# A change to a kernel

A Trainium2 kernel in raw Bass. Each change is traced through the code before it is run; then its result is given, and at the end why.

## The inputs

From the reference program:

~~~python
D_MODEL = 1024
BATCH = 1
SEQ = 512
DEPTH = 1
D_MIX = 2 * D_MODEL
D_CONV = D_MIX // 2
D_LRU = D_MIX - D_CONV
CONV_GROUPS = 8
LRU_HEADS = 8
LRU_HEAD_DIM = D_LRU // LRU_HEADS
CONV_KERNEL = 31
SHORT_CONV = 4
LRU_C = 8.0
D_IN = 3 * D_CONV + 2 * D_LRU
EPS = 1e-6
N_META = 16
GRID_W = 64
Q_BLOCK = 128
ROPE_THETA = 10000.0
MLA_HEADS = 4
Q_LORA = 256
KV_LORA = 128
NOPE_DIM = 128
ROPE_DIM = 64
V_DIM = 128
QK_DIM = NOPE_DIM + ROPE_DIM
GQA_HEADS = 4
GQA_KV_HEADS = 2
GQA_DIM = 128
AXIAL_HALF = GQA_DIM // 2
MLA_WIDTH = MLA_HEADS * V_DIM
GQA_WIDTH = GQA_HEADS * GQA_DIM
MIX_WIDTH = MLA_WIDTH + GQA_WIDTH
IN_SPLITS = (Q_LORA, KV_LORA, ROPE_DIM, GQA_HEADS * GQA_DIM, GQA_KV_HEADS * GQA_DIM, GQA_KV_HEADS * GQA_DIM)
IN_COLS = sum(IN_SPLITS)
IN_OFFSETS = tuple(int(o) for o in np.cumsum(IN_SPLITS)[:-1])
N_EXPERTS = 32
TOP_K = 4
D_FF = D_MODEL
SWIGLU_LIMIT = 7.0
SWIGLU_ALPHA = 1.702
RMS_EPS = 1e-6
LN_EPS = 1e-5
DEEPNORM_ALPHA = (2.0 * DEPTH) ** 0.25
def setup_inputs(seed=0):
    out = dict(first_inputs(seed))
    for name, value in second_inputs(seed + 1).items():
        if name != "x":
            out[name + "_2"] = value
    return out
def setup_inputs(seed=0):
    import zlib
    import numpy as np
    out = dict(_drawn_inputs(seed))
    spreads = {}
    factors = {'dw_b': 4.444,
     'cln_b': 6.888,
     'pw2_b': 3.803,
     'br': 8.0,
     'bi': 4.67,
     'g_q_a_2': 4.67,
     'g_q_gqa_2': 5.606,
     'g_k_gqa_2': 5.089,
     'b_router_2': 3.538,
     'b_gate_up_2': 8.0,
     'b_down_2': 6.41,
     'ln2_b_2': 2.853}
    for name, (base, spread) in spreads.items():
        noise = np.random.default_rng([zlib.crc32(name.encode()), seed]).standard_normal(out[name].shape)
        drawn = base * np.exp(spread * noise) if base else spread * noise
        out[name] = __import__('jax').numpy.asarray(drawn.astype(out[name].dtype))
    for name, factor in factors.items():
        out[name] = (out[name] * factor).astype(out[name].dtype)
    return out
~~~

## The kernel

This version passes the check below. Parts that the changes do not touch are left out, as marked.

~~~python
from contextlib import ExitStack
import math
import concourse.bass as bass
from concourse import mybir
F32 = mybir.dt.float32
F32R = mybir.dt.float32r
I32 = mybir.dt.int32
U32 = mybir.dt.uint32
ALU = mybir.AluOpType
ACT = mybir.ActivationFunctionType
AX = mybir.AxisListType
P = 128
D = 1024
KD = D // P
T = 512
TC = T // P
META = 16
L = T + META
LC = TC + 1
TAPS = 31
STAPS = 4
EPS_RMS = 1e-6
EPS_LN1 = 1e-6
EPS_LN2 = 1e-5
ALPHA = 2.0 ** 0.25
E = 32
TOPK = 4
HM = 4
NOPE, ROPE = 128, 64
# ... lines 30 to 57 left out
T_OUT = T_PW2 + N_PW2
T_IN2 = T_OUT + N_OUT
# ... lines 60 to 68 left out
class Steps:
    def __init__(self, eng, sem):
        self.eng, self.sem, self.n = eng, sem, 0
    def go(self, ins):
        self.n += 1
        ins.then_inc(self.sem, 1)
    def wait(self):
        self.eng.wait_ge(self.sem, self.n)
    def link(self, ins):
        self.go(ins)
        self.wait()
def program(nc, a, out, h1_dram, y_dram):
    with ExitStack() as ctx:
        sems = {}
        def sig(name):
            if name not in sems:
                sems[name] = ctx.enter_context(nc.semaphore(name))
            return sems[name]
        def sb(name, shape, dt=F32):
            return ctx.enter_context(nc.sbuf_tensor(name, shape, dt))
        ps = ctx.enter_context(nc.psum_tensor("ps", [P, 8, 512], F32))
# ... lines 90 to 92 left out
        qk_rows = sb("qk_rows", [P, 2 * P + E])
# ... lines 94 to 101 left out
        def ch(name, k=0, n=1):
            o = CHAN[name][0] + k
            return chan[:, o:o + n]
        def cst(name, lo=0, hi=None, p=P):
            o, n = CONST[name]
            return const[0:p, o + lo:o + (n if hi is None else hi)]
        class Area:
            def __init__(self, at=0):
                self.at = at
            def take(self, *shape):
                n = math.prod(shape)
                assert self.at + n <= ARENA, (self.at, n)
                v = arena[:, self.at:self.at + n]
                self.at += n
                if len(shape) == 2:
                    v = v.rearrange("p (a b) -> p a b", b=shape[1])
                if len(shape) == 3:
                    v = v.rearrange("p (a b c) -> p a b c", b=shape[1], c=shape[2])
                return v
        m1 = Area()
# ... lines 122 to 132 left out
        gate1 = m1.take(D)
        mod_row = lru.rearrange("p a b -> p (a b)")
        rep = m1.take(2, T)
        assert m1.at - 4 * D >= 0
        rows1 = Area(m1.at - 2 * T - D - 3 * D).take(3, D)
        scs = Area(KD * T).take(KD, T)
        x2 = Area(0).take(TC, D)
        m2 = Area(0)
        qnT = m2.take(HM, T)
        rtmp = m2.take(2, 384)
        tab = m2.take(LC, 192)
        assert m2.at <= KD * T
        m2 = Area(KD * T)
        qanT = m2.take(2, T)
        kvanT = m2.take(L)
        krT = m2.take(L)
        qpT = m2.take(2, T)
# ... lines 150 to 153 left out
        after_h = m2.at
        hT2 = m2.take(KD, L)
        at_z = m2.at
        zA = m2.take(LC, 448)
        zB = m2.take(TC, 512)
        zC = m2.take(LC, 512)
        knT = m2.take(HM, L)
        qgT = m2.take(4, T)
        kgT = m2.take(2, L)
        rot = m2.take(6 * P)
        pe_rot = m2.take(4 * ROPE + P)
        m2 = Area(at_z)
# ... lines 166 to 171 stand in the diff
        h1T = hT2
        m3 = Area(0)
        xe = m3.take(D)
        ysb = m3.take(D)
# ... lines 176 to 181 left out
        assert m3.at <= AT_H - KD * E
# ... lines 183 to 219 left out
        x2_ss, x2_ln, x2_rstd = (col(n, TC) for n in ("x2_ss", "x2_ln", "x2_rstd"))
        emb_mean, emb_var, emb_ln, emb_rstd = (col(n, LC) for n in ("emb_mean", "emb_var", "emb_ln", "emb_rstd"))
        bn_part = col("bn_part", 12 * LC).rearrange("p (t s) -> p t s", t=LC)
        bn_mv = col("bn_mv", 2 * LC).rearrange("p (t s) -> p t s", t=LC)
        z_ss, z_ln = col("z_ss", 9 * LC), col("z_ln", 9 * LC)
# ... lines 225 to 231 left out
        idx_2 = sb("idx_2", [P, 1], I32)
        idx_s = sb("idx_s", [P, 1], I32)
        eint = sb("eint", [1, ITEMS], I32)
# ... lines 235 to 240 stand in the diff
        def wait_tile(eng, n):
            eng.wait_ge(tile_ready[n % RING1], 16 * (n // RING1 + 1))
        def tile(n):
            return ring[:, n % RING1, :]
        def last_use(n):
# ... lines 246 to 253 left out
            if n < T_IN2:
                return sig("out_used"), n - T_OUT + 1
            if n < T_Q:
                return sig("z_ready"), (LC, LC + TC, 2 * LC + TC)[(n - T_IN2) // 2]
            if n == T_Q:
                return sig("qp_ps"), TC
# ... lines 260 to 265 stand in the diff
            if c in BY_POOL:
                return sig("lo_pool"), i * len(BY_POOL) + (BY_POOL.index(c) + 1)
            return sig("lo_ready"), i * (CHUNKS - len(BY_POOL)) + len([x for x in range(c + 1) if x not in BY_POOL])
        def low_chunk(tt, i, c):
            return tt(split[:, c % SPLITS, 1, :], chunk(c), split[:, c % SPLITS, 0, :], ALU.subtract).then_inc(low_ready(0, c)[0], 1)
        def both_rows(tt, e):
            ident = cst("ident", 0, 2 * E, 2 * E)
            return tt(eo[:], ident[:, bass.ds(e, 1)].to_broadcast([2 * E, P]), ident[:, bass.ds(e + E, 1)].to_broadcast([2 * E, P]),
# ... lines 274 to 284 left out
        def _(sp):
            sp.dma_start(chan[:], a["chan"]).then_inc(sig("chan_in"), 16)
            sp.dma_start(const[:], a["const"]).then_inc(sig("const_in"), 16)
            def load(n, dst, src):
                if n >= RING1:
                    sp.wait_ge(*last_use(n - RING1))
                sp.dma_start(dst, src).then_inc(tile_ready[n % RING1], 16)
# ... lines 292 to 305 left out
            for n in range(N_IN2):
                g, kk = n // 2, n % 2
                lo, w = ((0, 448), (448, 512), (960, 512))[g]
# ... lines 309 to 316 left out
            def expert_tile(j, e):
                x = ring[:, j % SLOTS, :] if j % SLOTS < RING1 else ext[:, j % SLOTS - RING1, :]
                if j < 8:
                    half, g = j // 4, j % 4
                    src = a["w_gate_up_2"][bass.ds(e, 1), g * 256:(g + 1) * 256, half * D:(half + 1) * D]
                else:
                    src = a["w_down_2"][bass.ds(e, 1), (j - 8) * 256:(j - 7) * 256, :]
                sp.dma_start(x.rearrange("p (k n) -> p k n", k=2), src.rearrange("o (k p) n -> p (o k) n", p=P)).then_inc(tile_ready[j % SLOTS], 16)
# ... lines 325 to 348 left out
            for t in range(TC):
                sp.wait_ge(sig("out_ready"), t + 1)
                sp.dma_start(out[t * P:(t + 1) * P, :], h1[:, t, :]).then_inc(sig("out_written"), 16)
            sp.wait_ge(sig("out_written"), 16 * TC)
        @block.gpsimd
        def _(pool):
# ... lines 355 to 357 left out
            pool.dma_start(rows1.rearrange("p a b -> p (a b)"),
                           a["rows"][:, ROWS["final_g"]:ROWS["final_g"] + 3 * D].partition_broadcast(P)).then_inc(sig("rows1_in"), 16)
            pool.wait_ge(sig("u_ready"), 2 * N_IN)
# ... lines 361 to 366 stand in the diff
            pool.dma_start(tab[:, 0:TC, :], a["tab"][0:T, :].rearrange("(t p) n -> p t n", p=P)).then_inc(sig("tab_in"), 16)
            pool.dma_start(tab[0:META, TC, :], a["tab"][T:L, :]).then_inc(sig("tab_in"), 16)
            load_rows(qk_rows[:], "g_qk", 2 * P + E, sig("rows2_in"))
# ... lines 370 to 376 left out
            for t in range(TC):
                pool.wait_ge(sig("h1_ready"), t + 1)
                pool.dma_start(h1_dram[t * P:(t + 1) * P, :], h1[:, t, :]).then_inc(sig("h1_stored"), 16)
# ... lines 380 to 422 left out
        def _(pe):
            mm = nc.tensor.matmul
# ... lines 425 to 439 left out
            def channel_var(pe):
                for k in range(KD):
                    pe.wait_ge(sig("vsq"), k + 1)
                    nc.tensor.matmul(ps[:, 5, :], cst("mean"), rep[:, k % 2, :], start=(k == 0), stop=(k == KD - 1)).then_inc(sig("vsq_summed"), 1)
            def attention(pe):
                mm = nc.tensor.matmul
# ... lines 446 to 468 left out
                def weigh(u):
# ... lines 470 to 473 left out
                    for c in range(LC):
                        r = rows_of(c)
                        if hh < HM:
                            val = vm[0:r, c, hh * P:(hh + 1) * P]
                        else:
# ... lines 479 to 485 stand in the diff
                for u in range(len(UNITS)):
                    turn(u)
                    if u + 2 < len(UNITS):
                        scores(u + 2)
                    weigh(u)
            def item_index(first=False):
                for c in range(TC):
                    i = mm(ps[:, 4, 0:2], oh[:, c, :], dcur[:, c, :], start=(c == 0), stop=(c == TC - 1))
                    if first and c == 0:
# ... lines 495 to 629 left out
            pe.wait_ge(sig("gate1"), 2)
            for n in range(N_OUT):
# ... lines 632 to 634 left out
                for kk in range(4):
                    k = 4 * g + kk
                    src = scs[:, k, :] if k < KD else ylru[:, k - KD, :]
                    for t in range(TC):
# ... lines 639 to 649 stand in the diff
                for k in range(KD):
                    i = nc.tensor.transpose(ps[:, b + k // 4, (k % 4) * P:(k % 4) * P + r], h[0:r, t, k * P:(k + 1) * P],
# ... lines 652 to 729 stand in the diff
                pe.wait_ge(sig("o_norm"), 2 * (t + 1))
                if t >= 1:
                    pe.wait_ge(sig("oT"), 8 * t)
                for k in range(KD):
                    i = nc.tensor.transpose(ps[:, k // 4, (k % 4) * P:(k % 4 + 1) * P], o_tok[:, t, k * P:(k + 1) * P], IDENT)
# ... lines 735 to 764 left out
        def _(act):
# ... lines 766 to 771 left out
            act.dma_start(gate1[:], a["rows"][:, ROWS["gate_b"]:ROWS["gate_b"] + D].partition_broadcast(P)).then_inc(sig("gateb_in"), 16)
            act.wait_ge(sig("chan_in"), 16)
            A(c_sig, ch("c", 0, 8), ACT.Sigmoid).then_inc(sig("c_sig"), 1)
# ... lines 775 to 786 left out
            A(mod_row[0:1, 0:D], ps[0:1, 0:2, :].rearrange("p a b -> p (a b)"), ACT.Copy).then_inc(sig("mod_row"), 1)
            def lru_act(j):
# ... lines 789 to 795 left out
                A(r, ps[:, b, :], ACT.Sigmoid, bias=ch("br", j)).then_inc(sig("gates_taken"), 1)
                A(ig, ps[:, b + 1, :], ACT.Sigmoid, bias=ch("bi", j)).then_inc(sig("gates_taken"), 1)
                act.wait_ge(sig("gates_taken"), 2 * j + 2)
                st.go(A(s, r, ACT.Tanh, scale=rate[:, j:j + 1]))
                A(al, r, ACT.Exp, scale=nrate[:, j:j + 1]).then_inc(sig("a_ready"), 1)
                st.wait()
                act.wait_ge(sig("a_ready"), j + 1)
                st.link(A(r, s, ACT.Ln, bias=cst("tiny")))
                A(s, s, ACT.Ln, bias=ONE).then_inc(sig("logs"), 1)
                act.wait_ge(sig("logd"), j + 1)
                A(r, r, ACT.Exp, scale=0.5, bias=cst("hln2")).then_inc(sig("mult"), 1)
# ... lines 807 to 818 left out
            for k in range(KD):
# ... lines 820 to 822 left out
                A(rep[:, k % 2, :], vc[:, k, :], ACT.Square).then_inc(sig("vsq"), 1)
            act.wait_ge(sig("vsq_summed"), KD)
            st.link(A(rep[:, 0, :], ps[:, 5, :], ACT.Ln, bias=cst("eps6")))
            A(rep[:, 1, :], rep[:, 0, :], ACT.Exp, scale=-0.5).then_inc(sig("rstd"), 1)
            act.wait_ge(sig("u_taken"), N_IN)
            for k in range(KD):
                act.wait_ge(sig("vscaled"), k + 1)
# ... lines 830 to 892 stand in the diff
                act.wait_ge(sig("nmax"), u + 1)
                if u >= 2:
                    act.wait_ge(sig("probT_ps"), u - 1)
                A(pr[:, u % 2, :], ps[:, 2 * (u % 2):2 * (u % 2) + 2, :].rearrange("p a b -> p (a b)")[:, 0:L], ACT.Exp,
                  bias=nmaxs[:, u:u + 1], scale=scale, accum_out=psums[:, u:u + 1]).then_inc(sig("prob"), 1)
            def turned(u):
# ... lines 899 to 901 left out
                A(pT[:, u % 2, 0:T], ps[:, 4, :], ACT.Copy).then_inc(sig("probT"), 1)
                A(pT[0:META, u % 2, T:LC * P], ps[0:META, 5, 0:P], ACT.Copy).then_inc(sig("probT"), 1)
# ... lines 904 to 913 left out
            A(o_rstd, o_ln, ACT.Exp, scale=-0.5).then_inc(sig("o_rstd"), 1)
            for t in range(TC):
                act.wait_ge(sig("oT_ps"), t + 1)
                for k in range(KD):
                    A(oT[:, k, t * P:(t + 1) * P], ps[:, k // 4, (k % 4) * P:(k % 4 + 1) * P], ACT.Copy, scale=ch("g_o", k)).then_inc(sig("oT"), 1)
            act.wait_ge(sig("ln1_var"), 1)
            st.link(A(ln_ln, ln_var, ACT.Ln, bias=cst("eps5")))
            A(ln_rstd, ln_ln, ACT.Exp, scale=-0.5).then_inc(sig("ln1_rstd"), 1)
            for t in range(TC):
                act.wait_ge(sig("h1T_ps"), t + 1)
                for q in range(2):
                    A(h1T[:, 4 * q:4 * q + 4, t * P:(t + 1) * P], ps[:, q, :].rearrange("p (k n) -> p k n", k=4), ACT.Copy).then_inc(sig("h1T"), 1)
            for t in range(TC):
                act.wait_ge(sig("best"), 1)
                A(gates[:, t, :], v8[:, t, 0:TOPK], ACT.Exp, bias=nv0[:, t:t + 1], accum_out=gsum[:, t:t + 1]).then_inc(sig("gate_exp"), 1)
            act.wait_ge(sig("lists_ps"), 3)
            A(gT[0:E, :], ps[0:E, 4, :], ACT.Copy).then_inc(sig("gT"), 1)
            act.wait_ge(sig("bgu_in"), 32)
            A(bgu[:], bgu_raw[0:2 * E, :], ACT.Copy).then_inc(sig("bgu_hi"), 1)
            def high(x, q, bank, signal):
                A(x[:, 0, 4 * q:4 * q + 4, :], ps[:, bank, :].rearrange("p (k n) -> p k n", k=4), ACT.Copy).then_inc(signal, 1)
# ... lines 935 to 981 left out
        def _(dve):
# ... lines 983 to 1020 left out
            def conv_taps(count):
                for _ in range(count):
# ... lines 1023 to 1026 left out
                    src = v[:, j, q:q + T]
# ... lines 1028 to 1049 left out
            for n in range(N_IN):
# ... lines 1051 to 1056 left out
                elif n < 16:
# ... lines 1058 to 1062 left out
                    st.wait()
                    dve.wait_ge(sig("u_taken"), n + 1)
                    x_ = xs[:, j % 2, :]
                    if j == 0:
                        st.wait()
# ... lines 1068 to 1077 left out
                else:
# ... lines 1079 to 1085 left out
                    st.wait()
                if n == 18:
                    dve.wait_ge(sig("mean_ps"), 1)
                    for k in range(KD):
                        V.tensor_tensor(vc[:, k, :], vc[:, k, :], ps[:, 4, :], ALU.subtract).then_inc(sig("vcent"), 1)
            dve.wait_ge(sig("rstd"), 2)
            for k in range(KD):
                V.scalar_tensor_tensor(vc[:, k, :], vc[:, k, :], ch("cln_g", k), rep[:, 1, :], ALU.mult, ALU.mult).then_inc(sig("vscaled"), 1)
            for k in range(KD):
                dve.wait_ge(sig("v_sig"), k + 1)
                V.scalar_tensor_tensor(vc[:, k, :], vc[:, k, :], ch("cln_b", k), sgt[:, k % 2, :], ALU.add, ALU.mult).then_inc(sig("vln"), 1)
            dve.wait_ge(sig("gateb_in"), 16)
            dve.wait_ge(sig("gate_used"), N_GATE)
            for q in range(2):
                V.scalar_tensor_tensor(gate1[:, q * 512:(q + 1) * 512], ps[:, 6 + q, :], 1.0, gate1[:, q * 512:(q + 1) * 512],
                                       ALU.add, ALU.add).then_inc(sig("gate1"), 1)
            for m in range(KD):
                dve.wait_ge(sig("pw2_ready"), m + 1)
# ... lines 1104 to 1165 stand in the diff
                st.go(V.tensor_tensor(t1, x1, cos, ALU.mult))
                st.link(V.tensor_tensor(t2, x2_, sin, ALU.mult))
                st.link(V.tensor_tensor(dst1, t1, t2, ALU.subtract))
                st.go(V.tensor_tensor(t1, x1, sin, ALU.mult))
                st.link(V.tensor_tensor(t2, x2_, cos, ALU.mult))
                i = V.tensor_tensor(dst2, t1, t2, ALU.add)
                if signal is None:
# ... lines 1173 to 1182 stand in the diff
                c1, s1 = tab[0:r, t, 0:32], tab[0:r, t, 32:64]
# ... lines 1184 to 1222 stand in the diff
                dve.wait_ge(sig("scores_ps"), u + 1)
                st.link(V.tensor_reduce(nmaxs[:, u:u + 1], ps[:, 2 * (u % 2):2 * (u % 2) + 2, :].rearrange("p a b -> p (a b)")[:, 0:L],
                                        AX.X, ALU.max))
                V.tensor_scalar(nmaxs[:, u:u + 1], nmaxs[:, u:u + 1], -scale, None, ALU.mult).then_inc(sig("nmax"), 1)
# ... lines 1227 to 1244 left out
            for half in range(2):
                c_ = slice(half * 512, (half + 1) * 512)
                dve.wait_ge(sig("o_used"), 2 * (half + 1))
                for t in range(TC):
                    V.scalar_tensor_tensor(h1[:, t, c_], h[:, t, c_], ALPHA, ps[:, 4 * half + t, :], ALU.mult, ALU.add).then_inc(sig("mix_taken"), 1)
# ... lines 1250 to 1258 stand in the diff
            i.then_inc(sig("ln1_var"), 1)
            dve.wait_ge(sig("ln1_rstd"), 1)
            dve.wait_ge(sig("ln1_rows_in"), 32)
            for t in range(TC):
                st.link(V.tensor_scalar(h1[:, t, :], h1[:, t, :], bn_mv[:, t, 0:1], ln_rstd[:, t:t + 1], ALU.subtract, ALU.mult))
                st.link(V.tensor_tensor(h1[:, t, :], h1[:, t, :], ln_rows[:, 0, :], ALU.mult))
                V.tensor_tensor(h1[:, t, :], h1[:, t, :], ln_rows[:, 1, :], ALU.add).then_inc(sig("h1_ready"), 1)
            dve.wait_ge(sig("logits_ps"), 1)
            st.link(V.tensor_tensor(logit, ps[:, 2, 0:TC * E].rearrange("p (t e) -> p t e", t=TC),
                                    qk_rows[:, 2 * P:2 * P + E].rearrange("p (o e) -> p o e", o=1).to_broadcast([P, TC, E]), ALU.add))
# ... lines 1269 to 1271 left out
            st.wait()
# ... lines 1273 to 1280 left out
            V.tensor_reduce(routed, over_k(mk), AX.X, ALU.add).then_inc(sig("masks"), 1)
# ... lines 1282 to 1287 left out
            V.tensor_reduce(gmat, over_k(mkt), AX.X, ALU.add).then_inc(sig("masks"), 1)
# ... lines 1289 to 1294 left out
            st.wait()
# ... lines 1296 to 1324 left out
                def link(self, ins):
                    self.n += 1
                    ins.then_inc(sig("item_step"), 1)
                    dve.wait_ge(sig("item_step"), self.i * self.per + (self.before + self.n))
# ... lines 1329 to 1497 left out
~~~

## The check

Each version is built for the chip and then run in the instruction-level simulator with its race detector on. The run must end, and the outputs must be finite and agree with the reference within bounds. A version can fail by a data race, a semaphore race, a deadlock, NaN or inf, wrong values, a read of memory that it has not written, or a refusal by the build. The simulator fills memory that was never written with NaN and refuses most reads of bytes that still belong to an earlier tile.

## Change 1, to the kernel above

~~~diff
--- before.py
+++ after.py
@@ -166,6 +166,7 @@
         vm = m2.take(LC, 512)
         pT = m2.take(2, LC * P)
         junk = Area(at_z).take(D)
+        qrot = Area(at_z + 5 * 512).take(TC, 256)
         o_tok = Area(after_h).take(TC, D)
         oT = Area(0).take(KD, T)
         h1 = h
@@ -235,6 +236,7 @@
         nint = sb("nint", [1, 1], I32)
         def rows_of(t):
             return P if t < TC else META
+        BANK_QN = [4 + (2 * LC + TC - 4 + j) % 4 for j in range(HM)]
         ONE = cst("one")
         IDENT = cst("ident")
         tile_ready = [sig(f"tile{s}_ready") for s in range(SLOTS)]
@@ -260,6 +262,8 @@
             if n == T_KV:
                 return sig("vm_ps"), LC
             return sig("o_used"), n - T_O + 1
+        Z_UNITS = [(g, t) for g in range(3) for t in range(LC) if (g, t) != (1, TC)]
+        AT_A, AT_B, AT_C, AT_QP = 0, LC, LC + TC, 2 * LC + TC
         UNITS = [(hh, qt) for hh in range(8) for qt in range(TC)]
         loads_before = [len([n for n in range(N_PHASE1) if n % RING1 == s_]) if s_ < RING1 else 0 for s_ in range(SLOTS)]
         def low_ready(i, c):
@@ -361,6 +365,12 @@
             pool.dma_start(x2[:], a["x"].rearrange("(t p) d -> p t d", p=P)).then_inc(sig("xtok_in"), 16)
             pool.wait_ge(sig("out_used"), N_OUT)
             pool.dma_start(h[0:META, TC, :], a["meta_tokens_2"][:, :]).then_inc(sig("meta_in"), 16)
+            for t in range(LC):
+                r = rows_of(t)
+                pool.wait_ge(sig("h_scaled"), t + 1)
+                if t == 0:
+                    pool.wait_ge(sig("rows1_in"), 16)
+                nc.gpsimd.tensor_tensor(h[0:r, t, :], h[0:r, t, :], rows1[0:r, 2, :], ALU.add).then_inc(sig("h_ready"), 1)
             def load_rows(dst, name, n, signal):
                 pool.dma_start(dst, a["rows"][:, ROWS[name]:ROWS[name] + n].partition_broadcast(P)).then_inc(signal, 16)
             pool.wait_ge(sig("h_ready"), LC)
@@ -479,7 +489,7 @@
                             val = zC[0:r, c, 256 + (hh - HM) // 2 * P:256 + ((hh - HM) // 2 + 1) * P]
                         i = mm(ps[:, 6 + u % 2, 0:P], pT[0:r, u % 2, c * P:(c + 1) * P], val, start=(c == 0), stop=(c == LC - 1))
                     i.then_inc(sig("o_ps"), 1)
-                pe.wait_ge(sig("kn"), HM + 1)
+                pe.wait_ge(sig("qkn"), 2 * HM + 1)
                 pe.wait_ge(sig("qpT"), TC)
                 scores(0)
                 scores(1)
@@ -639,11 +649,11 @@
                         i = mm(ps[:, 4 * half + t, :], src[:, t * P:(t + 1) * P], w[:, kk, :],
                                start=(k == 0), stop=(k == 2 * KD - 1))
                 i.then_inc(sig("out_used"), 1)
-            for t in range(LC):
+            def turn_h(t):
                 r = rows_of(t)
                 b = 2 * (t % 2)
-                if t < 2:
-                    pe.wait_ge(sig("x2"), 2 * TC)
+                if t == 0:
+                    pe.wait_ge(sig("x2"), TC)
                 pe.wait_ge(sig("h_ready"), t + 1)
                 if t >= 2:
                     pe.wait_ge(sig("hT2"), 2 * (t - 1))
@@ -652,78 +662,100 @@
                                             cst("ident", 0, r, r))
                     if k % 4 == 3:
                         i.then_inc(sig("hT2_ps"), 1)
-            unit = 0
-            for g in range(3):
+            def z_unit(unit):
+                g, t = Z_UNITS[unit]
                 wd = (448, 512, 512)[g]
-                for t in range(LC):
-                    if g == 1 and t == TC:
-                        continue
-                    r = rows_of(t)
-                    b = 4 + unit % 4
-                    if unit >= 4:
-                        pe.wait_ge(sig("z"), unit - 3)
-                    for k in range(KD):
-                        if t == 0 and k % 4 == 0:
-                            wait_tile(pe, T_IN2 + 2 * g + k // 4)
-                        if unit == 0 and k == 0:
-                            pe.wait_ge(sig("hT2"), 2 * LC)
-                        w = tile(T_IN2 + 2 * g + k // 4)[:, 0:4 * wd].rearrange("p (k n) -> p k n", k=4)
-                        i = mm(ps[0:r, b, 0:wd], hT2[:, k, t * P:t * P + r], w[:, k % 4, :],
-                               start=(k == 0), stop=(k == KD - 1))
-                    i.then_inc(sig("z_ready"), 1)
-                    unit += 1
-            for t in range(LC):
-                r = rows_of(t)
-                pe.wait_ge(sig("small_qk"), t + 1)
-                if t >= 1:
-                    pe.wait_ge(sig("turned"), 3 * t)
-                ident = cst("ident", 0, r, r)
+                r = rows_of(t)
+                if unit < 4:
+                    pe.wait_ge(sig("x2"), TC + unit + 1)
+                else:
+                    pe.wait_ge(sig("z"), unit - 3)
+                if g == 0:
+                    pe.wait_ge(sig("hT2"), 2 * t + 2)
+                for k in range(KD):
+                    if t == 0 and k % 4 == 0:
+                        wait_tile(pe, T_IN2 + 2 * g + k // 4)
+                    w = tile(T_IN2 + 2 * g + k // 4)[:, 0:4 * wd].rearrange("p (k n) -> p k n", k=4)
+                    i = mm(ps[0:r, 4 + unit % 4, 0:wd], hT2[:, k, t * P:t * P + r], w[:, k % 4, :],
+                           start=(k == 0), stop=(k == KD - 1))
+                i.then_inc(sig("z_ready"), 1)
+            def turn_a(t):
+                r = rows_of(t)
+                pe.wait_ge(sig("rotated"), AT_A + t + 1)
+                if t == 0:
+                    pe.wait_ge(sig("hT2"), 2 * LC)
+                else:
+                    pe.wait_ge(sig("turned"), t)
                 for j in range(4):
                     if j < 2 and t == TC:
                         continue
                     src = zA[0:r, t, j * P:(j + 1) * P] if j < 3 else pe_rot[0:r, 4 * ROPE:4 * ROPE + P]
-                    i = nc.tensor.transpose(ps[:, 0, j * P:j * P + r], src, ident)
+                    i = nc.tensor.transpose(ps[:, 0, j * P:j * P + r], src, cst("ident", 0, r, r))
                 i.then_inc(sig("turned_ps"), 1)
-                for j in range(4):
-                    if t < TC:
-                        i = nc.tensor.transpose(ps[:, 1, j * P:j * P + r], rot[0:r, j * P:(j + 1) * P], ident)
+            def turn_heads(t, n_, src, bank, first):
+                r = rows_of(t)
+                pe.wait_ge(sig("rotated"), first + t + 1)
+                if t >= 1:
+                    pe.wait_ge(sig("turned"), first + t)
+                for j in range(n_):
+                    i = nc.tensor.transpose(ps[:, bank, j * P:j * P + r], src[0:r, j * P:(j + 1) * P], cst("ident", 0, r, r))
+                i.then_inc(sig("turned_ps"), 1)
+            turn_h(0)
+            for t in range(LC):
+                if t + 1 < LC:
+                    turn_h(t + 1)
+                z_unit(t)
+            for t in range(LC):
                 if t < TC:
-                    i.then_inc(sig("turned_ps"), 1)
-                for j in range(2):
-                    i = nc.tensor.transpose(ps[:, 2, j * P:j * P + r], rot[0:r, (4 + j) * P:(5 + j) * P], ident)
-                i.then_inc(sig("turned_ps"), 1)
-            pe.wait_ge(sig("turned"), 3 * LC - 1)
+                    z_unit(LC + t)
+                turn_a(t)
+            for t in range(LC):
+                z_unit(LC + TC + t)
+                if t < TC:
+                    turn_heads(t, 4, rot[:, 0:512], 1, AT_B)
             wait_tile(pe, T_Q)
             wq = tile(T_Q)[:, 0:1536].rearrange("p (k n) -> p k n", k=2)
+            pe.wait_ge(sig("turned"), LC)
             for j in range(HM):
+                pe.wait_ge(sig("z"), 2 * LC + TC - 3 + j)
                 for k in range(2):
-                    i = mm(ps[:, 4 + j, :], wq[:, k, j * 192:j * 192 + P], qanT[:, k, :], start=(k == 0), stop=(k == 1))
-                i.then_inc(sig("qn_ps"), 1)
+                    i = mm(ps[:, BANK_QN[j], :], wq[:, k, j * 192:j * 192 + P], qanT[:, k, :], start=(k == 0), stop=(k == 1))
+                i.then_inc(sig("qkn_ps"), 1)
+            pe.wait_ge(sig("turned"), LC + TC)
             for t in range(TC):
                 for k in range(2):
-                    i = mm(ps[:, 0, 0:256], qanT[:, k, t * P:(t + 1) * P],
+                    i = mm(ps[:, t // 2, t % 2 * 256:(t % 2 + 1) * 256], qanT[:, k, t * P:(t + 1) * P],
                            wq[:, k, :].rearrange("p (h n) -> p h n", h=HM)[:, :, P:192], start=(k == 0), stop=(k == 1))
                 i.then_inc(sig("qp_ps"), 1)
-                pe.wait_ge(sig("qp_rot"), t + 1)
-                for j in range(2):
-                    i = nc.tensor.transpose(ps[:, 1, j * P:(j + 1) * P], pe_rot[:, j * P:(j + 1) * P], IDENT)
-                i.then_inc(sig("qpT_ps"), 1)
-                pe.wait_ge(sig("qpT"), t + 1)
             wait_tile(pe, T_KV)
             wkv = tile(T_KV)[:, 0:D]
-            for j in range(HM):
-                pe.wait_ge(sig("qn"), j + 1)
-                mm(ps[:, 4 + j, :], wkv[:, j * 256:j * 256 + P], kvanT[:, 0:T], start=True, stop=True).then_inc(sig("kn_ps"), 1)
+            for t in range(LC):
+                turn_heads(t, 2, rot[:, 512:768], 2 + t % 2, AT_C)
+                if t < HM:
+                    pe.wait_ge(sig("qkn"), t + 1)
+                    mm(ps[:, BANK_QN[t], :], wkv[:, t * 256:t * 256 + P], kvanT[:, 0:T], start=True, stop=True).then_inc(sig("qkn_ps"), 1)
             for j in range(HM):
                 i = mm(ps[:, 3, j * META:(j + 1) * META], wkv[:, j * 256:j * 256 + P], kvanT[:, T:L], start=True, stop=True)
-            i.then_inc(sig("kn_ps"), 1)
+            i.then_inc(sig("qkn_ps"), 1)
             for t in range(LC):
                 r = rows_of(t)
-                if t >= 1:
-                    pe.wait_ge(sig("vm"), t)
-                i = mm(ps[0:r, 2, :], kvanT[:, t * P:t * P + r],
+                if t < TC:
+                    pe.wait_ge(sig("qkn"), HM + t + 1)
+                else:
+                    pe.wait_ge(sig("turned"), 2 * LC + TC)
+                bank = BANK_QN[t] if t < TC else 2
+                i = mm(ps[0:r, bank, :], kvanT[:, t * P:t * P + r],
                        wkv.rearrange("p (h n) -> p h n", h=HM)[:, :, P:256], start=True, stop=True)
                 i.then_inc(sig("vm_ps"), 1)
+            for t in range(TC):
+                pe.wait_ge(sig("rotated"), AT_QP + t + 1)
+                if t < 2:
+                    pe.wait_ge(sig("vm"), t + 1)
+                else:
+                    pe.wait_ge(sig("qpT"), t - 1)
+                for j in range(2):
+                    i = nc.tensor.transpose(ps[:, BANK_QN[t % 2], j * P:(j + 1) * P], qrot[:, t, j * P:(j + 1) * P], IDENT)
+                i.then_inc(sig("qpT_ps"), 1)
             pe.wait_ge(sig("vm"), LC)
             attention(pe)
             for t in range(TC):
@@ -830,63 +862,88 @@
                 if k >= 2:
                     act.wait_ge(sig("vln"), k - 1)
                 A(sgt[:, k % 2, :], vc[:, k, :], ACT.Sigmoid, bias=ch("cln_b", k)).then_inc(sig("v_sig"), 1)
-            for t in range(TC):
-                act.wait_ge(sig("x2"), TC + t + 1)
-                st.link(A(junk, x2[:, t, :], ACT.Square, accum_out=x2_ss[:, t:t + 1]))
-            st.link(A(x2_ln, x2_ss, ACT.Ln, scale=1.0 / D, bias=cst("eps6")))
-            A(x2_rstd, x2_ln, ACT.Exp, scale=-0.5).then_inc(sig("rstd_x2"), 1)
-            act.wait_ge(sig("emb_var"), 1)
-            st.link(A(emb_ln, emb_var, ACT.Ln, bias=cst("eps5")))
-            A(emb_rstd, emb_ln, ACT.Exp, scale=-0.5).then_inc(sig("emb_rstd"), 1)
-            for t in range(LC):
+            def norm_h(t):
+                if t < TC:
+                    act.wait_ge(sig("x2"), TC + t + 1)
+                    if t >= 1:
+                        act.wait_ge(sig("x2_ss"), t)
+                    A(junk, x2[:, t, :], ACT.Square, accum_out=x2_ss[:, t:t + 1]).then_inc(sig("x2_ss"), 1)
+                r = rows_of(t)
+                act.wait_ge(sig("emb_var"), t + 1)
+                st.link(A(emb_ln[0:r, t:t + 1], emb_var[0:r, t:t + 1], ACT.Ln))
+                A(emb_rstd[0:r, t:t + 1], emb_ln[0:r, t:t + 1], ACT.Exp, scale=-0.5).then_inc(sig("emb_rstd"), 1)
+            def h_out(t):
                 r = rows_of(t)
                 for q in range(2):
                     act.wait_ge(sig("hT2_ps"), 2 * t + q + 1)
                     A(hT2[:, 4 * q:4 * q + 4, t * P:t * P + r],
                       ps[:, 2 * (t % 2) + q, :].rearrange("p (k n) -> p k n", k=4)[:, :, 0:r], ACT.Copy).then_inc(sig("hT2"), 1)
-            unit = 0
-            for g in range(3):
+            def z_out(unit):
+                g, t = Z_UNITS[unit]
+                r = rows_of(t)
                 z, wd = ((zA, 448), (zB, 512), (zC, 512))[g]
-                for t in range(LC):
-                    if g == 1 and t == TC:
-                        continue
-                    r = rows_of(t)
-                    act.wait_ge(sig("z_ready"), unit + 1)
-                    A(z[0:r, t, :], ps[0:r, 4 + unit % 4, 0:wd], ACT.Copy).then_inc(sig("z"), 1)
-                    unit += 1
-            act.wait_ge(sig("z_ss"), 1)
-            st.link(A(z_ln, z_ss, ACT.Ln, scale=1.0 / P, bias=cst("eps6")))
-            A(z_ss, z_ln, ACT.Exp, scale=-0.5).then_inc(sig("z_rstd"), 1)
-            for t in range(LC):
+                act.wait_ge(sig("z_ready"), unit + 1)
+                A(z[0:r, t, :], ps[0:r, 4 + unit % 4, 0:wd], ACT.Copy).then_inc(sig("z"), 1)
+            def z_rstd(unit):
+                g, t = Z_UNITS[unit]
+                c_ = slice(9 * t + (0, 3, 7)[g], 9 * t + (3, 7, 9)[g])
+                act.wait_ge(sig("z_ss"), unit + 1)
+                st.link(A(z_ln[:, c_], z_ss[:, c_], ACT.Ln, scale=1.0 / P, bias=cst("eps6")))
+                A(z_ss[:, c_], z_ln[:, c_], ACT.Exp, scale=-0.5).then_inc(sig("z_rstd"), 1)
+            def a_out(t):
                 r = rows_of(t)
                 tk = slice(t * P, t * P + r)
-                act.wait_ge(sig("turned_ps"), 3 * t + 1)
+                act.wait_ge(sig("turned_ps"), AT_A + t + 1)
                 if t < TC:
                     for k in range(2):
                         st.go(A(qanT[:, k, tk], ps[:, 0, k * P:(k + 1) * P], ACT.Copy, scale=ch("g_q_a", k)))
-                st.go(A(kvanT[:, tk], ps[:, 0, 2 * P:2 * P + r], ACT.Copy, scale=ch("g_kv_a")))
+                st.link(A(kvanT[:, tk], ps[:, 0, 2 * P:2 * P + r], ACT.Copy, scale=ch("g_kv_a")))
                 A(krT[:, tk], ps[:, 0, 3 * P:3 * P + r], ACT.Copy).then_inc(sig("turned"), 1)
-                st.wait()
+            def b_out(t):
+                act.wait_ge(sig("turned_ps"), AT_B + t + 1)
+                A(qgT[:, :, t * P:(t + 1) * P], ps[:, 1, :].rearrange("p (h n) -> p h n", h=4), ACT.Copy).then_inc(sig("turned"), 1)
+            def c_out(t):
+                r = rows_of(t)
+                act.wait_ge(sig("turned_ps"), AT_C + t + 1)
+                A(kgT[:, :, t * P:t * P + r], ps[:, 2 + t % 2, 0:256].rearrange("p (h n) -> p h n", h=2)[:, :, 0:r], ACT.Copy).then_inc(sig("turned"), 1)
+            norm_h(0)
+            for t in range(LC):
+                if t + 1 < LC:
+                    norm_h(t + 1)
+                h_out(t)
+                if t >= 1:
+                    z_out(t - 1)
+                    z_rstd(t - 1)
+            z_out(TC)
+            z_rstd(TC)
+            for t in range(LC):
                 if t < TC:
-                    act.wait_ge(sig("turned_ps"), 3 * t + 2)
-                    A(qgT[:, :, tk], ps[:, 1, :].rearrange("p (h n) -> p h n", h=4), ACT.Copy).then_inc(sig("turned"), 1)
-                act.wait_ge(sig("turned_ps"), 3 * t + (3 if t < TC else 2))
-                A(kgT[:, :, tk], ps[:, 2, 0:256].rearrange("p (h n) -> p h n", h=2)[:, :, 0:r], ACT.Copy).then_inc(sig("turned"), 1)
+                    z_out(LC + t)
+                a_out(t)
+                if t < TC:
+                    z_rstd(LC + t)
+            for t in range(LC):
+                z_out(LC + TC + t)
+                if t < TC:
+                    b_out(t)
+                z_rstd(LC + TC + t)
             for j in range(HM):
-                act.wait_ge(sig("qn_ps"), j + 1)
-                A(qnT[:, j, :], ps[:, 4 + j, :], ACT.Copy).then_inc(sig("qn"), 1)
+                act.wait_ge(sig("qkn_ps"), j + 1)
+                A(qnT[:, j, :], ps[:, BANK_QN[j], :], ACT.Copy).then_inc(sig("qkn"), 1)
+            for t in range(LC):
+                c_out(t)
+                if t < HM:
+                    act.wait_ge(sig("qkn_ps"), HM + t + 1)
+                    A(knT[:, t, 0:T], ps[:, BANK_QN[t], :], ACT.Copy).then_inc(sig("qkn"), 1)
+            act.wait_ge(sig("qkn_ps"), 2 * HM + 1)
+            A(knT[:, :, T:L], ps[:, 3, 0:HM * META].rearrange("p (h n) -> p h n", h=HM), ACT.Copy).then_inc(sig("qkn"), 1)
+            for t in range(LC):
+                r = rows_of(t)
+                act.wait_ge(sig("vm_ps"), t + 1)
+                A(vm[0:r, t, :], ps[0:r, BANK_QN[t] if t < TC else 2, :], ACT.Copy).then_inc(sig("vm"), 1)
             for t in range(TC):
                 act.wait_ge(sig("qpT_ps"), t + 1)
-                A(qpT[:, :, t * P:(t + 1) * P], ps[:, 1, 0:256].rearrange("p (h n) -> p h n", h=2), ACT.Copy).then_inc(sig("qpT"), 1)
-            for j in range(HM):
-                act.wait_ge(sig("kn_ps"), j + 1)
-                A(knT[:, j, 0:T], ps[:, 4 + j, :], ACT.Copy).then_inc(sig("kn"), 1)
-            act.wait_ge(sig("kn_ps"), HM + 1)
-            A(knT[:, :, T:L], ps[:, 3, 0:HM * META].rearrange("p (h n) -> p h n", h=HM), ACT.Copy).then_inc(sig("kn"), 1)
-            for t in range(LC):
-                r = rows_of(t)
-                act.wait_ge(sig("vm_ps"), t + 1)
-                A(vm[0:r, t, :], ps[0:r, 2, :], ACT.Copy).then_inc(sig("vm"), 1)
+                A(qpT[:, :, t * P:(t + 1) * P], ps[:, BANK_QN[t % 2], 0:256].rearrange("p (h n) -> p h n", h=2), ACT.Copy).then_inc(sig("qpT"), 1)
             def probs(u):
                 hh, qt = UNITS[u]
                 scale = (NOPE + ROPE) ** -0.5 if hh < HM else P ** -0.5
@@ -1104,62 +1161,61 @@
                 V.scalar_tensor_tensor(scs[:, m, :], ps[:, m % 4, :], ch("pw2_b", m), scs[:, m, :], ALU.add, ALU.mult).then_inc(sig("yconv"), 1)
             dve.wait_ge(sig("xtok_in"), 16)
             dve.wait_ge(sig("gate1"), 2)
-            for half in range(2):
+            def add_y(half, t):
                 c_ = slice(half * 512, (half + 1) * 512)
-                dve.wait_ge(sig("out_used"), 4 * (half + 1))
-                for t in range(TC):
-                    tmp = rep[:, t % 2, :]
-                    st.link(V.tensor_tensor(tmp, ps[:, 4 * half + t, :], gate1[:, c_], ALU.mult))
-                    V.tensor_tensor(x2[:, t, c_], x2[:, t, c_], tmp, ALU.add).then_inc(sig("x2"), 1)
+                tmp = rep[:, t % 2, :]
+                st.link(V.tensor_tensor(tmp, ps[:, 4 * half + t, :], gate1[:, c_], ALU.mult))
+                V.tensor_tensor(x2[:, t, c_], x2[:, t, c_], tmp, ALU.add).then_inc(sig("x2"), 1)
+            dve.wait_ge(sig("out_used"), 4)
+            for t in range(TC):
+                add_y(0, t)
+            dve.wait_ge(sig("out_used"), 8)
             dve.wait_ge(sig("rows1_in"), 16)
-            dve.wait_ge(sig("rstd_x2"), 1)
-            dve.wait_ge(sig("meta_in"), 16)
-            dve.wait_ge(sig("x2"), 2 * TC)
-            st.link(V.memset(emb_var, 1.0))
-            for t in range(TC):
-                st.link(V.scalar_tensor_tensor(h[:, t, :], x2[:, t, :], x2_rstd[:, t:t + 1], rows1[:, 0, :], ALU.mult, ALU.mult))
-            st_h = bn_part
+            def norm_stats(t):
+                r = rows_of(t)
+                if t < TC:
+                    add_y(1, t)
+                    dve.wait_ge(sig("x2"), TC + t + 1)
+                    st.link(V.tensor_tensor(h[:, t, :], x2[:, t, :], rows1[:, 0, :], ALU.mult))
+                else:
+                    dve.wait_ge(sig("meta_in"), 16)
+                for q in range(2):
+                    st.go(V.bn_stats(bn_part[0:r, t, 6 * q:6 * q + 6], h[0:r, t, q * 512:(q + 1) * 512]))
+                st.wait()
+                st.link(V.bn_aggr(bn_mv[0:r, t, :], bn_part[0:r, t, :]))
+                v_ = emb_var[0:r, t:t + 1]
+                if t < TC:
+                    dve.wait_ge(sig("x2_ss"), t + 1)
+                    st.link(V.tensor_scalar(v_, x2_ss[:, t:t + 1], EPS_LN2 / D, EPS_LN2 * EPS_RMS, ALU.mult, ALU.add))
+                    V.tensor_tensor(v_, v_, bn_mv[:, t, 1:2], ALU.add).then_inc(sig("emb_var"), 1)
+                else:
+                    V.tensor_scalar(v_, bn_mv[0:r, t, 1:2], EPS_LN2, None, ALU.add).then_inc(sig("emb_var"), 1)
+            def norm_apply(t):
+                r = rows_of(t)
+                dve.wait_ge(sig("emb_rstd"), t + 1)
+                st.link(V.tensor_scalar(h[0:r, t, :], h[0:r, t, :], bn_mv[0:r, t, 0:1], emb_rstd[0:r, t:t + 1], ALU.subtract, ALU.mult))
+                V.tensor_tensor(h[0:r, t, :], h[0:r, t, :], rows1[0:r, 1, :], ALU.mult).then_inc(sig("h_scaled"), 1)
+            ss = z_ss.rearrange("p (t s) -> p t s", t=LC)
+            sq = qnT.rearrange("p a b -> p (a b)")[:, 0:512]
+            st.link(V.memset(z_ss, 1.0))
+            norm_stats(0)
             for t in range(LC):
-                r = rows_of(t)
-                for q in range(2):
-                    st.go(V.bn_stats(st_h[0:r, t, 6 * q:6 * q + 6], h[0:r, t, q * 512:(q + 1) * 512]))
-                st.wait()
-                st.link(V.bn_aggr(bn_mv[0:r, t, :], st_h[0:r, t, :]))
-                i = V.tensor_copy(emb_var[0:r, t:t + 1], bn_mv[0:r, t, 1:2])
-                if t < LC - 1:
-                    st.go(i)
-            i.then_inc(sig("emb_var"), 1)
-            dve.wait_ge(sig("emb_rstd"), 1)
-            for t in range(LC):
-                r = rows_of(t)
-                st.link(V.tensor_scalar(h[0:r, t, :], h[0:r, t, :], bn_mv[0:r, t, 0:1], emb_rstd[0:r, t:t + 1], ALU.subtract, ALU.mult))
-                st.link(V.tensor_tensor(h[0:r, t, :], h[0:r, t, :], rows1[0:r, 1, :], ALU.mult))
-                V.tensor_tensor(h[0:r, t, :], h[0:r, t, :], rows1[0:r, 2, :], ALU.add).then_inc(sig("h_ready"), 1)
-            ss = z_ss.rearrange("p (t s) -> p t s", t=LC)
-            st.link(V.memset(z_ss, 1.0))
-            sq = rot
-            for t in range(LC):
-                r = rows_of(t)
-                dve.wait_ge(sig("z"), t + 1)
-                st.link(V.tensor_tensor(sq[0:r, 0:384], zA[0:r, t, 0:384], zA[0:r, t, 0:384], ALU.mult))
-                st.link(V.tensor_reduce(ss[0:r, t, 0:3], sq[0:r, 0:384].rearrange("p (g n) -> p g n", g=3), AX.X, ALU.add))
-                st.link(V.tensor_tensor(ss[0:r, t, 0:1], ss[0:r, t, 0:1], ss[0:r, t, 1:2], ALU.add))
-                st.link(V.tensor_scalar(ss[0:r, t, 0:1], ss[0:r, t, 0:1], 0.5, None, ALU.mult))
-            for t in range(TC):
-                dve.wait_ge(sig("z"), LC + t + 1)
-                st.link(V.tensor_tensor(sq[:, 0:512], zB[:, t, :], zB[:, t, :], ALU.mult))
-                st.link(V.tensor_reduce(ss[:, t, 3:7], sq[:, 0:512].rearrange("p (g n) -> p g n", g=4), AX.X, ALU.add))
-            for t in range(LC):
-                r = rows_of(t)
-                dve.wait_ge(sig("z"), LC + TC + t + 1)
-                st.link(V.tensor_tensor(sq[0:r, 0:256], zC[0:r, t, 0:256], zC[0:r, t, 0:256], ALU.mult))
-                i = V.tensor_reduce(ss[0:r, t, 7:9], sq[0:r, 0:256].rearrange("p (g n) -> p g n", g=2), AX.X, ALU.add)
-                if t < LC - 1:
+                if t + 1 < LC:
+                    norm_stats(t + 1)
+                norm_apply(t)
+            def z_sums(unit):
+                g, t = Z_UNITS[unit]
+                r = rows_of(t)
+                z, n_, at = ((zA, 3, 0), (zB, 4, 3), (zC, 2, 7))[g]
+                dve.wait_ge(sig("z"), unit + 1)
+                x = z[0:r, t, 0:n_ * P]
+                st.link(V.tensor_tensor(sq[0:r, 0:n_ * P], x, x, ALU.mult))
+                i = V.tensor_reduce(ss[0:r, t, at:at + n_], sq[0:r, 0:n_ * P].rearrange("p (g n) -> p g n", g=n_), AX.X, ALU.add)
+                if g == 0:
                     st.link(i)
-            i.then_inc(sig("z_ss"), 1)
-            dve.wait_ge(sig("z_rstd"), 1)
-            dve.wait_ge(sig("tab_in"), 32)
-            dve.wait_ge(sig("rows2_in"), 16)
+                    st.link(V.tensor_tensor(ss[0:r, t, 0:1], ss[0:r, t, 0:1], ss[0:r, t, 1:2], ALU.add))
+                    i = V.tensor_scalar(ss[0:r, t, 0:1], ss[0:r, t, 0:1], 0.5, None, ALU.mult)
+                i.then_inc(sig("z_ss"), 1)
             rope = rtmp[:, 0, :]
             rope2 = rtmp[:, 1, :]
             def rotate(dst1, dst2, x1, x2_, cos, sin, t1, t2, signal=None):
@@ -1173,10 +1229,11 @@
                     st.link(i)
                 else:
                     i.then_inc(signal, 1)
-            for t in range(LC):
-                r = rows_of(t)
+            def rotate_a(t):
+                r = rows_of(t)
+                dve.wait_ge(sig("z_rstd"), t + 1)
                 if t >= 1:
-                    dve.wait_ge(sig("turned_ps"), 3 * t)
+                    dve.wait_ge(sig("turned_ps"), t)
                 if t < TC:
                     st.go(V.tensor_scalar(zA[0:r, t, 0:256], zA[0:r, t, 0:256], ss[0:r, t, 0:1], None, ALU.mult))
                 st.go(V.tensor_scalar(zA[0:r, t, 256:384], zA[0:r, t, 256:384], ss[0:r, t, 2:3], None, ALU.mult))
@@ -1184,39 +1241,52 @@
                 kr = pe_rot[0:r, 4 * ROPE:4 * ROPE + P]
                 x1, x2_ = zA[0:r, t, 384:416], zA[0:r, t, 416:448]
                 rotate(kr[:, 0:32], kr[:, 32:64], x1, x2_, c1, s1, rope[0:r, 0:32], rope2[0:r, 0:32])
-                st.link(V.tensor_copy(kr[:, 64:128], kr[:, 0:64]))
-                lo = 0 if t < TC else 4
+                V.tensor_copy(kr[:, 64:128], kr[:, 0:64]).then_inc(sig("rotated"), 1)
+            def rotate_heads(unit):
+                g, t = Z_UNITS[unit]
+                r = rows_of(t)
+                z, n_, at, col0, first = ((zB, 4, 0, 0, AT_B), (zC, 2, 4, P, AT_C))[g - 1]
+                dve.wait_ge(sig("z_rstd"), unit + 1)
+                if t >= 1:
+                    dve.wait_ge(sig("turned_ps"), first + t)
+                for q in range(n_):
+                    st.go(V.scalar_tensor_tensor(z[0:r, t, q * P:(q + 1) * P], z[0:r, t, q * P:(q + 1) * P], ss[0:r, t, 3 + at + q:4 + at + q],
+                                                 qk_rows[0:r, col0:col0 + P], ALU.mult, ALU.mult))
+                st.wait()
+                zz_ = z[0:r, t, 0:n_ * P].rearrange("p (h a b n) -> p h a b n", h=n_, a=2, b=2)
+                rr = rot[0:r, at * P:(at + n_) * P].rearrange("p (h a b n) -> p h a b n", h=n_, a=2, b=2)
+                t1 = rope[0:r, 0:n_ * 64].rearrange("p (h a n) -> p h a n", h=n_, a=2)
+                t2 = rope2[0:r, 0:n_ * 64].rearrange("p (h a n) -> p h a n", h=n_, a=2)
+                cc = tab[0:r, t, 64:128].rearrange("p (o a n) -> p o a n", o=1, a=2).to_broadcast([r, n_, 2, 32])
+                sn = tab[0:r, t, 128:192].rearrange("p (o a n) -> p o a n", o=1, a=2).to_broadcast([r, n_, 2, 32])
+                rotate(rr[:, :, :, 0, :], rr[:, :, :, 1, :], zz_[:, :, :, 0, :], zz_[:, :, :, 1, :], cc, sn, t1, t2, sig("rotated"))
+            for t in range(LC):
+                z_sums(t)
+            dve.wait_ge(sig("tab_in"), 32)
+            dve.wait_ge(sig("rows2_in"), 16)
+            for t in range(LC):
+                rotate_a(t)
+                dve.wait_ge(sig("rotated"), AT_A + t + 1)
                 if t < TC:
-                    for q in range(4):
-                        st.go(V.scalar_tensor_tensor(zB[:, t, q * P:(q + 1) * P], zB[:, t, q * P:(q + 1) * P], ss[:, t, 3 + q:4 + q],
-                                                     qk_rows[:, 0:P], ALU.mult, ALU.mult))
-                for q in range(2):
-                    st.go(V.scalar_tensor_tensor(zC[0:r, t, q * P:(q + 1) * P], zC[0:r, t, q * P:(q + 1) * P], ss[0:r, t, 7 + q:8 + q],
-                                                 qk_rows[0:r, P:2 * P], ALU.mult, ALU.mult))
-                st.wait()
-                cs_, sn_ = tab[0:r, t, 64:128], tab[0:r, t, 128:192]
-                for z, n_, at in ((zB, 4, 0), (zC, 2, 4)):
-                    if at < lo:
-                        continue
-                    zz_ = z[0:r, t, 0:n_ * P].rearrange("p (h a b n) -> p h a b n", h=n_, a=2, b=2)
-                    rr = rot[0:r, at * P:(at + n_) * P].rearrange("p (h a b n) -> p h a b n", h=n_, a=2, b=2)
-                    t1 = rope[0:r, 0:n_ * 64].rearrange("p (h a n) -> p h a n", h=n_, a=2)
-                    t2 = rope2[0:r, 0:n_ * 64].rearrange("p (h a n) -> p h a n", h=n_, a=2)
-                    cc = cs_.rearrange("p (o a n) -> p o a n", o=1, a=2).to_broadcast([r, n_, 2, 32])
-                    sn = sn_.rearrange("p (o a n) -> p o a n", o=1, a=2).to_broadcast([r, n_, 2, 32])
-                    rotate(rr[:, :, :, 0, :], rr[:, :, :, 1, :], zz_[:, :, :, 0, :], zz_[:, :, :, 1, :], cc, sn, t1, t2,
-                           sig("small_qk") if at == 4 else None)
+                    z_sums(LC + t)
+            for t in range(LC):
+                if t < TC:
+                    rotate_heads(LC + t)
+                    dve.wait_ge(sig("rotated"), AT_B + t + 1)
+                z_sums(LC + TC + t)
+            for t in range(LC):
+                rotate_heads(LC + TC + t)
+                dve.wait_ge(sig("rotated"), AT_C + t + 1)
             for t in range(TC):
                 dve.wait_ge(sig("qp_ps"), t + 1)
-                if t >= 1:
-                    dve.wait_ge(sig("qpT_ps"), t)
-                qv = ps[:, 0, 0:256].rearrange("p (h b n) -> p h b n", h=HM, b=2)
-                dv = pe_rot[:, 0:256].rearrange("p (h b n) -> p h b n", h=HM, b=2)
+                qv = ps[:, t // 2, t % 2 * 256:(t % 2 + 1) * 256].rearrange("p (h b n) -> p h b n", h=HM, b=2)
+                dv = qrot[:, t, :].rearrange("p (h b n) -> p h b n", h=HM, b=2)
                 c1 = tab[:, t, 0:32].rearrange("p (o n) -> p o n", o=1).to_broadcast([P, HM, 32])
                 s1 = tab[:, t, 32:64].rearrange("p (o n) -> p o n", o=1).to_broadcast([P, HM, 32])
                 t1 = rope[:, 0:128].rearrange("p (h n) -> p h n", h=HM)
                 t2 = rope2[:, 0:128].rearrange("p (h n) -> p h n", h=HM)
-                rotate(dv[:, :, 0, :], dv[:, :, 1, :], qv[:, :, 0, :], qv[:, :, 1, :], c1, s1, t1, t2, sig("qp_rot"))
+                rotate(dv[:, :, 0, :], dv[:, :, 1, :], qv[:, :, 0, :], qv[:, :, 1, :], c1, s1, t1, t2, sig("rotated"))
+                dve.wait_ge(sig("rotated"), AT_QP + t + 1)
             def nmax(u):
                 hh, qt = UNITS[u]
                 scale = (NOPE + ROPE) ** -0.5 if hh < HM else P ** -0.5
@@ -1250,9 +1320,9 @@
             dve.wait_ge(sig("mix_taken"), 2 * TC)
             for t in range(TC):
                 for q in range(2):
-                    st.go(V.bn_stats(st_h[:, t, 6 * q:6 * q + 6], h1[:, t, q * 512:(q + 1) * 512]))
+                    st.go(V.bn_stats(bn_part[:, t, 6 * q:6 * q + 6], h1[:, t, q * 512:(q + 1) * 512]))
                 st.wait()
-                st.link(V.bn_aggr(bn_mv[:, t, :], st_h[:, t, :]))
+                st.link(V.bn_aggr(bn_mv[:, t, :], bn_part[:, t, :]))
                 i = V.tensor_copy(ln_var[:, t:t + 1], bn_mv[:, t, 1:2])
                 if t < TC - 1:
                     st.go(i)
~~~

### Trace

1. The diff, in order.
   - Area: adds `qrot` at `at_z + 2560`, 4 x 256 columns.
   - Tables: adds `BANK_QN`, which is (2*5+4-4+j)%4+4, so banks 6, 7, 4, 5. Adds `Z_UNITS` (14 units) and `AT_A, AT_B, AT_C, AT_QP` = 0, 5, 9, 14.
   - Pool: adds the last bias of the embedding norm, reading `h` and `rows1[2]`, with semaphores `h_scaled` and `h_ready`.
   - Attention: entry waits on `qkn` 9.
   - PE: `turn_h` (banks 0 to 3) and `z_unit` (banks 4 to 7) are interleaved. `turn_a` uses bank 0, `turn_heads` banks 1, 2 and 3. q, k and v products use `BANK_QN`, except the meta columns of k (bank 3) and the v product of t=4 (bank 2), and qp products banks 0 and 1.
   - ACT: `norm_h`, `h_out`, `z_out`, `z_rstd`, `a_out`, `b_out`, `c_out`, with semaphores `x2_ss`, `emb_rstd`, `hT2`, `z`, `z_rstd`, `turned`, `qkn`, `vm`, `qpT`.
   - DVE: `add_y`, `norm_stats`, `norm_apply`, `z_sums` (scratch `sq` moved into `qnT`), `rotate_a`, `rotate_heads`, and the qp rotation into `qrot`.
   - The later norm names `bn_part` directly in place of `st_h`.

2. `qrot` covers at_z+2560 to at_z+3584. From at_z, `zA` is 0..2240, `zB` 2240..4288, `zC` 4288..6848; `vm` is 0..2560 and `pT` 2560..3840. Does `qrot` hit live data? It lies over `zB` and `pT`. DVE writes it after every `rotate_heads` of `zB` has been waited for with `rotated`. `pT` is written only after attention starts, which waits `qpT` 4. No conflict.

3. Pool. `pool.wait_ge(sig("h_scaled"), t + 1)` follows DVE's last write of `h[t]`, and PE waits `h_ready` t+1. The operands are SBUF fp32 add inputs, so GpSimd's lack of PSUM access is not touched. Each tile reads only its own partitions of `h`, which DVE, not Pool, wrote, and of `rows1[2]`, which comes by DMA and for which Pool waits `rows1_in`. For t=4 the meta rows come by DMA, and DVE waits `meta_in` before its norm. Closed.

4. PE start. `turn_h(0)` writes banks 0 and 1 after `x2` 4. `add_y(0, 0..3)` read banks 0 to 3 and give `x2` = 4, so those banks are free. `z_unit(0)` writes bank 4 after `x2` 5, which is `add_y(1,0)`, the reader of bank 4. `z_unit(3)` waits `x2` 8 for bank 7, and `z_unit(4)` waits `z` 1 for bank 4. The banks close, per the PSUM page of the Trainium skill, which asks for guards by bank.

5. Early norm, first trips. DVE `norm_stats(0)` waits `x2` 5, writes `h[0]`, takes the statistics, then waits `dve.wait_ge(sig("x2_ss"), t + 1)` = 1. ACT `norm_h(0)` waits `x2` 5, squares into `junk` and gives `x2_ss` 1, then waits `emb_var` 1. DVE gives `emb_var` 1 and ACT gives `emb_rstd` 1. The exchange works for one tile, and each later tile up to t=3 needs the same exchange.

6. DVE order, written out from the printed loop:
   - `norm_stats(0)`
   - t=0: `norm_stats(1)`, `norm_apply(0)`
   - t=1: `norm_stats(2)`, `norm_apply(1)`
   - t=2: `norm_stats(3)`, `norm_apply(2)`
   - t=3: `norm_stats(4)`, `norm_apply(3)`
   - t=4: `norm_apply(4)`
   - only then `for t in range(LC): z_sums(t)`.

   `norm_stats(3)` needs `x2_ss` 4.

7. ACT order:
   - `norm_h(0)`
   - t=0: `norm_h(1)`, `h_out(0)`
   - t=1: `norm_h(2)`, `h_out(1)`, `z_out(0)`, `z_rstd(0)`
   - t=2: `norm_h(3)`, and so on.

   The fourth `x2_ss` increment is in `norm_h(3)`, so it stands behind `z_rstd(0)`.

8. What does `z_rstd(0)` wait for? Its line is `act.wait_ge(sig("z_ss"), unit + 1)`, so `z_ss` 1. The printed increment is `i.then_inc(sig("z_ss"), 1)` at the end of `z_sums`. The memset of `z_ss` uses `st.link`, which raises the step semaphore only. So `z_ss` stays 0 until DVE reaches `z_sums(0)`, after all the norms.

9. Does ACT get as far as that wait? `norm_h(2)` needs `emb_var` 3. DVE `norm_stats(2)` needs `x2` 7, from its own `add_y`, and `x2_ss` 3, from `norm_h(2)` before that wait. Both are met. `h_out(1)` needs `hT2_ps` 4 from `turn_h(1)`, which needs `h_ready` 2: DVE `norm_apply(1)` at t=1, then Pool. Met. `z_out(0)` needs `z_ready` 1. PE's `z_unit(0)` needs `x2` 5, `hT2` 2 and its weight tiles. Met, provided the loads arrive; if they did not, ACT would stop even earlier. ACT then stops at `z_ss` 1.

10. The cycle: ACT at `z_rstd(0)` waits for DVE `z_sums(0)`. DVE at t=2 in `norm_stats(3)` waits for `x2_ss` 4, which ACT gives in `norm_h(3)`, after `z_rstd(0)`. `x2_ss` stays at 3 and `z_ss` at 0. A semaphore wait on an engine's own stream blocks what follows it in that stream, and the Trainium overview says the engines synchronise only through semaphores, so nothing else frees either side. PE then waits for `h_ready` 3, and Pool for `h_scaled` 3, which is behind DVE.

11. Could a race be reported before the stop? `junk` (at_z..at_z+1024) overlaps `zA[:, 0, :]` (at_z..at_z+448). Before the stop ACT writes `junk` in `norm_h(0)` to `norm_h(2)` and then `zA[0]`. DVE waits `x2_ss` 3 before giving `emb_var` 3, and ACT waits that before `z_out(0)`, so the writes are ordered. `add_y` still uses `gate1` and `rep` while `hT2[0]` is written. The lines giving those offsets are left out, so no overlap can be shown. `sq` now lies in `qnT`, over `x2`, but it is first written in `z_sums`, which is not reached.

12. Behind the stop there is a second fault. `norm_h(3)` would write `junk` after `z_out(0)` and overwrite `zA[0]`. Even `z_sums(0)` running early would leave `rotate_a(0)` reading squares of `x2`. The program never gets that far.

13. Remaining places, briefly. `turned_ps` and `turned` count 5, 9 and 14, matching `AT_A`, `AT_B` and `AT_C`. `qkn` counts 4 for q, 4 for k and 1 for the meta columns, giving 9. For the v products, `qkn` 4+t+1 frees `BANK_QN[t]`.

14. Weighing. The wait cycle between ACT's `z_rstd(0)` and DVE's `norm_stats(3)` is certain on every schedule and is met before the overwrite of `zA[0]`. No race is shown ahead of it. The forecast is a hang: ACT waits for `z_ss` 1 and DVE for `x2_ss` 4 for ever.

Verdict before the run: it deadlocks (chance of passing: 2 in 100).

### Result

The version deadlocked.

~~~text
DeadlockException: Deadlock detected!
simulate(): machine quiescent with 23 timeline(s) still parked — deadlock:
  core 0 I-1344: parked on SemWait { wait: SyncWait { sync_type: semaphore, id: 133, ant_name: Some("h_ready"), wait_mode: sem_ge_imm, wait_value: Some(3), wait_reg: None }, receive_overhead_ns: 12 }
  core 0 I-146: parked on SemWait { wait: SyncWait { sync_type: semaphore, id: 113, ant_name: Some("z_ready"), wait_mode: sem_ge_imm, wait_value: Some(5), wait_reg: None }, receive_overhead_ns: 0 }
  core 0 I-3023: parked on SemWait { wait: SyncWait { sync_type: semaphore, id: 231, ant_name: Some("z_ss"), wait_mode: sem_ge_imm, wait_value: Some(1), wait_reg: None }, receive_overhead_ns: 8 }
  core 0 I-414: parked on SemWait { wait: SyncWait { sync_type: semaphore, id: 132, ant_name: Some("h_scaled"), wait_mode: sem_ge_imm, wait_value: Some(3), wait_reg: None }, receive_overhead_ns: 35 }
  core 0 I-4701: parked on SemWait { wait: SyncWait { sync_type: semaphore, id: 228, ant_name: Some("x2_ss"), wait_mode: sem_ge_imm, wait_value: Some(4), wait_reg: None }, receive_overhead_ns: 7 }
[cut]
~~~

## Trying a fix

Step 10 found it: ACT's `z_rstd(0)` is parked on `z_ss` 1 and DVE's `norm_stats(3)` on `x2_ss` 4. Every `z_rstd` must follow `norm_h(4)`. Step 12's overwrite needs `z_out(0)` behind `norm_h(3)`, so the copies move back one turn too.

~~~diff
--- before.py
+++ after.py
@@ -912,9 +912,10 @@
                     norm_h(t + 1)
                 h_out(t)
-                if t >= 1:
-                    z_out(t - 1)
-                    z_rstd(t - 1)
+                if t >= 2:
+                    z_out(t - 2)
+            z_out(TC - 1)
             z_out(TC)
-            z_rstd(TC)
+            for t in range(LC):
+                z_rstd(t)
             for t in range(LC):
                 if t < TC:
~~~

ACT now finishes all five `norm_h` calls before its first `z_ss` wait, and `emb_var` 4 orders the last `junk` write before `z_out(0)`. PE first needs `z` 1 in `z_unit(4)`, after `turn_h(4)`, which needs only `h_out(2)`, so no new cycle forms. The counts stay 14 for `z`, `z_ss` and `z_rstd`. The remaining risk is an overlap of `hT2` or `zA` with `gate1`, `rep` or `rows1`, whose offsets rest on left-out lines. A pass is likely. Chance of passing: 80 in 100.

The patched version passed the check.

The pass confirms that the cycle is gone; the patched version was not run on a chip. The patch cures both faults in ACT's order and gives up one turn of overlap in the `z_out` copies. No run tested that shift alone, so its need rests on the printed offsets. The forecast's "which needs only `h_out(2)`" is false: `turn_h(4)` also waits `h_ready` 5. Its overlap risk was a guess at left-out offsets.

## Why change 1 failed

The rule comes from the code: an in-order stream must not wait for a signal whose producer first needs a later instruction of that stream. Before the change ACT ran every square and norm before it copied any z tile, and waited for `z_ss` once, after all copies; that also kept `junk` clear of `zA`. A chip would likely hang too, since the overview page says engines synchronise only through semaphores; not run.

The trace in hindsight. The forecast was right. Step 10 decided it, joining the wait found in step 8 to the orders of steps 6 and 7. Step 13 has a slip: the running totals 5, 9 and 14 of `turned_ps` and `turned` match `AT_B`, `AT_C` and `AT_QP`, while `AT_A`, `AT_B` and `AT_C` are 0, 5 and 9, as step 1 says. Step 9 rested on left-out weight loads; the wait parked on `z_ss` shows that ACT got past `z_out(0)`. Step 11 left the placement of `gate1` and `rep` open. The patched version keeps the writes of `hT2[0]` beside `add_y` and passed, so no clash was reported there. The second fault of step 12 follows from the printed offsets but was not run, as the hang comes first. The patched version leaves `junk` in place and issues `z_out(0)` after `norm_h(3)`.

To carry over. When phases of two engines are interleaved tile by tile, write out both call orders and check, for each wait, that its producer does not first need something placed later in the waiting stream. Then check that scratch shared with the newly overlapped phase, like `junk` over `zA`, is not written between a shared tile's write and its last read.
